# A change to a kernel

A Trainium2 kernel in raw Bass. Each change is traced through the code before it is run; then its result is given, and at the end why.

## The inputs

From the reference program:

~~~python
D_MODEL = 1024
BATCH = 1
SEQ = 512
DEPTH = 2
GRID_W = 64
CTX_LEN = 256
N_MIXERS = 2
N_ATTN_LAYERS = (DEPTH + N_MIXERS - 1) // N_MIXERS
N_RET_LAYERS = DEPTH // N_MIXERS
HEAD_DIM = 64
N_HEADS = D_MODEL // HEAD_DIM
N_KV_HEADS = N_HEADS // 4
GQA_GROUP = N_HEADS // N_KV_HEADS
WINDOW = 128
ATTN_BLOCK = 128
ATTN_PROJ = (N_HEADS + 2 * N_KV_HEADS) * HEAD_DIM
RET_HEADS = D_MODEL // 256
RET_QK_DIM = D_MODEL // RET_HEADS
RET_V_DIM = 2 * D_MODEL // RET_HEADS
RET_VWIDTH = 2 * D_MODEL
RET_CHUNK = 128
RET_PROJ = 2 * D_MODEL + 2 * RET_VWIDTH
D_FF = -(-8 * D_MODEL // (3 * 256)) * 256
ROPE_BASE = 10000.0
EPS = 1e-6
NEG_INF = -1e30
N_GROUPS = 4
GROUP_W = D_MODEL // N_GROUPS
HEADS = 4
HEAD_DIM_2 = GROUP_W // HEADS
CHUNK = 128
DIFF_QK = HEAD_DIM_2 // 2
ROT_HALF = DIFF_QK // 2
ROPE_THETA = 10000.0
Q_BLOCK = 128
D_FF_2 = 2816
G_AU, G_AV, G_BX, G_BB, G_BC, G_CF, G_DQ, G_DK, G_DV = range(9)
IN_COLS = 9 * GROUP_W
KV_COL0 = G_DK * GROUP_W
def setup_inputs(seed=0):
    out = dict(first_inputs(seed))
    for name, value in second_inputs(seed + 1).items():
        if name != "x":
            out[name + "_2"] = value
    return out
def setup_inputs(seed=0):
    import zlib
    import numpy as np
    out = dict(_drawn_inputs(seed))
    spreads = {}
    factors = {'norm1_g': 6.986,
     'norm2_g': 5.839,
     'attn_q_norm': 8.0,
     'attn_k_norm': 8.0,
     'attn_sink': 8.0,
     'ret_gn_g': 8.0,
     'norm1_g_2': 5.331,
     'norm2_g_2': 26.606,
     'gmlp_bs_2': 64.0,
     'lambda_q1_2': 41.89,
     'lambda_k1_2': 5.937,
     'lambda_q2_2': 119.643,
     'lambda_k2_2': 8.0,
     'subln_g_2': 200.0,
     'final_g_2': 23.787,
     'gmlp_ws_2': 2.704}
    for name, (base, spread) in spreads.items():
        noise = np.random.default_rng([zlib.crc32(name.encode()), seed]).standard_normal(out[name].shape)
        drawn = base * np.exp(spread * noise) if base else spread * noise
        out[name] = jnp.asarray(drawn.astype(out[name].dtype))
    for name, factor in factors.items():
        out[name] = (out[name] * factor).astype(out[name].dtype)
    return out
~~~

## The kernel

This version passes the check below. Parts that the changes do not touch are left out, as marked.

~~~python
from contextlib import ExitStack
import concourse.bass as bass
from concourse import mybir
import numpy as np
ALU = mybir.AluOpType
ACT = mybir.ActivationFunctionType
F32 = mybir.dt.float32
F32R = mybir.dt.float32r
BF16 = mybir.dt.bfloat16
AX = mybir.AxisListType.X
P = 128
D = 1024
KT = D // P
S = 512
L = 256
T = S + L
# ... lines 17 to 33 left out
ALL = ((0, S, 0), (S, T, 1))
# ... lines 35 to 49 left out
    def up(self, name, event, by=1):
        h = self.handle(name)
        self.n[name] += by
        self.values[name, event] = self.n[name]
        return h, by
# ... lines 55 to 63 left out
def halves_order(l, ch):
    js = range(plain(l, ch), CHUNKS[l][ch])
    out = []
    for j in js:
        if j == js[0]:
            out += [(j, 1), (j, 2), (j, 6), (j, 7), (j, 5)]
        elif j < js[-1]:
# ... lines 71 to 96 left out
class Weights:
    def __init__(self):
        self.units, self.first = plan_units()
        self.keys, self.place, self.before, self.pairs = [], {}, {}, []
# ... lines 101 to 106 left out
        u = 0
        while u < len(self.units):
            if u in plain_to:
                l, ch = plain_to[u]
                up = self.first["up", l, ch]
                for j, i in halves_order(l, ch):
                    self.put((up + 2 * j, i), 1)
                self.pairs += range(u, self.first["down", l, ch], 2)
                u = self.first["down", l, ch]
            else:
                self.put(u, 2)
                u += 1
        self.order = {k: n for n, k in enumerate(self.keys)}
# ... lines 120 to 126 stand in the diff
        self.batch, done = {}, 0
        for n, key in enumerate(self.keys):
            end = max(done, n + 1)
            behind = self.narrow[key]
            while key not in in_norm and end < len(self.keys) and type(self.keys[end]) is int:
                b = self.before[self.keys[end]]
                if b is not None and (behind is None or self.order[b] > self.order[behind]):
                    break
                end += 1
            self.batch[key], done = self.keys[done:end], end
    def put(self, key, width):
        self.narrow_at += self.narrow_at % width
        s = self.narrow_at % 4
# ... lines 140 to 146 left out
        self.before[key] = max(held)[1] if held else None
# ... lines 148 to 162 left out
class Memory:
    def __init__(self, nc, ctx, W):
# ... lines 165 to 167 left out
        self.X = t("X", [P, KT, T])
        self.HH = t("HH", [P, KT, T], F32R)
        self.HI6 = self.top - 8 * T
        self.HL = t("HL", [P, KT, T], F32R)
# ... lines 172 to 184 left out
        self.ONE = t("ONE", [P, P])
# ... lines 186 to 189 left out
        self.PS = [ctx.enter_context(nc.psum_tensor(f"PS{b}", [P, 1024], F32)) for b in range(4)]
# ... lines 191 to 214 left out
        return self.WL[:, at:at + self.W.size(key)]
    def raw(self, key):
        if type(key) is int:
            return self.WR[key % 3][:, 0:self.W.size(key)]
        u, i = key
        if i in (3, 5, 6):
            return self.SF[(5, 6, 3).index(i)][:, :]
        tile, at = {1: (u, 0), 2: (u, H), 7: (u + 1, 0), 4: (u + 1, H)}[i]
        return self.WR[tile % 3][:, at:at + H]
    def first_ada(self, stage):
        self.AR0 = []
        for i, at in enumerate(FIRST_ADA):
            self.top = stage + at
# ... lines 228 to 233 stand in the diff
        self.XH = t("XH", [P, 3, 4, Q], F32R)
        split = self.top
        self.XL = t("XL", [P, 3, 4, Q], F32R)
        self.D2 = t("D2", [P, 5, 2, T], F32R)
        self.AT = [t(f"AT{i}", [P, D]) for i in range(2)]
        wide = self.top
        self.CB = t("CB", [P, 2, D])
        self.SF = [t(f"SF{i}", [P, H]) for i in range(3)]
        self.top = split
        self.XF = t("XF", [P, 3, 4, Q])
        self.top = stage + 12 * 1024
        self.D1 = t("D1", [P, 2, 8, S], F32R)
        self.top = stage + 12 * 1024
        self.D3 = t("D3", [P, 8, 2, T], F32R)
        tiles = [self.D2 if l in HALVED else self.D3 if segments(l) == ALL else self.D1 for l in range(4)]
# ... lines 249 to 257 left out
        self.TT = [t(f"TT{i}", [P, T]) for i in range(5)]
        self.RS = t("RS", [P, T])
        self.RI = t("RI", [P, T])
# ... lines 261 to 365 left out
def segments(l):
    return ALL if l in (0, 2) else IMG
def groups(tag):
    if tag in ("1b", "3b", "final"):
        return (0, L, 0), (L, S, 0)
    return ALL if tag == "3a" else ALL[::-1]
# ... lines 372 to 382 left out
def square_place(M, tag, k):
    return M.SQ4[k - 4] if tag == "1b" else M.WK[k % 2]
# ... lines 385 to 395 left out
    return M.NORM[tag in ("1a", "2a", "3a", "final")][:2]
# ... lines 397 to 400 left out
    return M.NORM[tag in ("1a", "2a", "3a", "final")][2][(KT * g + k) % 5][:, 0:b - a]
def mean_place(ps, tag):
    return ps[0] if tag in ("1a", "2a", "3a") else ps[2]
QK = (8, 9, 0, 1, 2, 3, 4, 5, 6, 7)
# ... lines 405 to 459 left out
                at["up", ch, j] = tiles
# ... lines 461 to 470 left out
def tensor_program(PE, M, on, FIRST):
    PS, HH, HL, WH, WL = M.PS, M.HH, M.HL, M.hi, M.lo
    def product(u, dst, src, nk, segs, after=None, ready=None, between=None):
        PE.wait_ge(*on("w_lo", u))
        if after:
            PE.wait_ge(*on(*after))
        hi, lo = src
        for k in range(nk):
            if between:
                between(k)
            if ready:
                PE.wait_ge(*on(ready[0], (*ready[1:], k)))
            for i, (w, h) in enumerate(((WH, hi), (WH, lo), (WL, hi))):
                for a, b, _ in segs:
                    mm = PE.matmul(dst[:, a:b], w(u)[:, k * P:(k + 1) * P], h[:, k, a:b],
                                   start=(k == 0 and i == 0), stop=(k == nk - 1 and i == 2))
        mm.then_inc(*on.up("product", u))
    def product_tiles(u, dst, tiles, segs):
        for k in tiles:
            for i, (w, h) in enumerate(((WH, HH), (WH, HL), (WL, HH))):
# ... lines 491 to 495 left out
    def product_groups(u, dst, tag, between):
        for g, (a, b, _) in enumerate(groups(tag)):
            side = ((0, 2), *((k, k + 1) for k in range(2, KT - 2)), (KT - 2, KT))
            for k0, k1 in side if g == context_first(tag) else ((0, KT),):
                for v in range(2):
                    if g == 0 and k0 == 0:
                        PE.wait_ge(*on("w_lo", u + v))
                    for k in range(k0, k1):
                        between(g, v, k)
                        if v == 0:
                            PE.wait_ge(*on("h_lo", (tag, g, k)))
                        for i, (w, h) in enumerate(((WH, HH), (WH, HL), (WL, HH))):
# ... lines 508 to 524 left out
    def mean_part(tag, g, i):
        a, b, _ = groups(tag)[g]
        left = KT - alone(tag)
        PE.wait_ge(*(on("squared", (tag, alone(tag) + i - 1, g)) if i else on("square_summed", piece(tag, alone(tag) - 1, g))))
        t = square_place(M, tag, alone(tag) + i - 1)[:, a:b] if i else M.WK[2][:, a:b]
        mm = PE.matmul(mean_place(PS, tag)[:, a:b], M.ONE[:, :], t, start=(i == 0), stop=(i == left))
# ... lines 531 to 533 left out
        left = KT - alone(tag)
        last = len(tail_tiles(tag)[1])
        if g == 1 and v == 0 and k == 2:
            for i in range(left + 1 if context_first(tag) else left - last + 1):
                mean_part(tag, 0, i)
        if g == 1 and v == 0 and k == TAIL_AT and not context_first(tag):
            for i in range(left - last + 1, left + 1):
                mean_part(tag, 0, i)
    def beside_head(tag):
        def between(g, v, k):
            at = (3, 5) if context_first(tag) else (2, 3)
            if g == 0 and v == 0 and k in at:
                left = KT - alone(tag)
                last = len(tail_tiles(tag)[1])
# ... lines 548 to 554 stand in the diff
            for v in range(2):
                for k in range(k0, k1):
                    if v == 0:
# ... lines 558 to 563 stand in the diff
                                           start=(k == 0 and i == 0), stop=(k == KT - 1 and i == 2))
                if k1 == KT:
                    mm.then_inc(*on.up("product", u + v))
    def product_rows(u, nk, k0, width, tiles, dst, first, last, ready=None, paired=False, event=None, between=None, done=True):
        PE.wait_ge(*on("w_lo", u))
        for at in range(nk * len(tiles)):
            if between:
                between(at)
            k, m = (at // len(tiles), tiles[at % len(tiles)]) if ready else (at % nk, tiles[at // nk])
            if ready and m == tiles[0]:
                PE.wait_ge(*on(ready[0], (*ready[1:], k0 + k)))
            for i, (h, w) in enumerate(((HH, WH), (HH, WL), (HL, WH))):
                mm = PE.matmul(dst(m), h[:, k0 + k, m * P:(m + 1) * P], w(u)[:, k * width:(k + 1) * width],
                               start=(first and k == 0 and i == 0 and not (paired and m % 2)),
# ... lines 578 to 585 left out
            if half == 0 and before is not None:
                PE.wait_ge(*on("ada_copied", before))
            for q in range(4):
                mm = PE.matmul(M.acc[32 * q:32 * q + 32, :], M.CAC[:, l // 2, 4 * half + q, :], buf[half][:, q, :],
                               start=(half == 0), stop=(half == 1))
            mm.then_inc(*on.up("ada_sum", (l, nb, half)))
    def ada_turn(l, nb, ev):
        PE.wait_ge(*on("ada_copied", (l, nb)))
        for s in range(4):
            c = FIRST_PARTS[nb] * 8 + 2 * s
            mm = PE.matmul(M.tr[:, c:c + 2], ev[:, s * P:(s + 1) * P], M.SEL[:, :],
                           start=True, stop=True)
        mm.then_inc(*on.up("ada_turned", (l, nb)))
# ... lines 599 to 609 stand in the diff
        if k == 1:
            first_part(2)
# ... lines 612 to 618 stand in the diff
        if l == 0:
            PE.wait_ge(*on("o_lo", (5, 1)))
        if l:
            product_pair(u, PS, segs, ("mix_lo", l), between)
        for n in range(2 * (l > 0), KT - 2):
            product(u + n, PS[n % 2], (HH, HL), KT, segs, ("x_out", (l, n - 2)) if n > 1 else None)
        product_tail(u + KT - 2, (HH, HL), KT, f"{l}b", [("x_out", (l, n)) for n in (KT - 4, KT - 3)])
    def halves(l, ch):
        up, nj, c0 = FIRST["up", l, ch], CHUNKS[l][ch], start(l, ch)
        js = range(plain(l, ch), nj)
        moving = {1: (HH[:, 0:4, 0:Q], HL[:, 0:4, 0:Q]), 2: (HH[:, 4:8, 0:Q], HL[:, 4:8, 0:Q]),
                  3: (HH[:, 4:8, Q:T], HL[:, 4:8, Q:T]), 4: (HH[:, 0:4, Q:T], HL[:, 0:4, Q:T]),
                  5: (M.XH[:, 0], M.XL[:, 0]), 6: (M.XH[:, 1], M.XL[:, 1]), 7: (M.XH[:, 2], M.XL[:, 2])}
        for j, i in halves_order(l, ch):
# ... lines 633 to 637 left out
            if i == 1:
                if j - 2 in js:
                    PE.wait_ge(*(on("up_half", (l, jj - 2, 1)) if l == 0 else on("kept", (l, jj - 2, 3))))
                elif ch and s == 0:
                    PE.wait_ge(*on("x_down", (l, ch - 1, KT - 2)))
                elif ch == 0 and s:
# ... lines 644 to 646 left out
            if i == 7:
                if j - 2 in js:
                    PE.wait_ge(*on("joined", (l, jj - 2, 4)))
                elif ch:
# ... lines 651 to 668 left out
    def feed_forward(l):
        segs = segments(l)
        gate = "gate_taken" if l < 2 else "gate_taken_conv"
        D = M.DH[l], M.DL[l]
        for ch, nj in enumerate(CHUNKS[l]):
            up, down, c0 = FIRST["up", l, ch], FIRST["down", l, ch], start(l, ch)
            for j in range(plain(l, ch)):
# ... lines 676 to 678 left out
                elif ch:
# ... lines 680 to 685 left out
                product(up + 2 * j, gate_place(PS, jj), (HH, HL), KT, segs, free[0] if jj > 1 else None)
                product(up + 2 * j + 1, PS[1], (HH, HL), KT, segs, free[1])
# ... lines 688 to 701 left out
        u, nk, segs = FIRST["down", l, ch], CHUNKS[l][ch], segments(l)
# ... lines 703 to 716 left out
    def context_mean(k):
        if k == 5:
            PE.wait_ge(*on("context_squared", 0))
            PE.matmul(mean_place(PS, "2a")[:, S:T], M.ONE[:, :], M.WK[2][:, S:T], start=True, stop=True).then_inc(
                *on.up("mean_square", ("2a", 0)))
    def attention():
        u = FIRST["qkv"]
        buf = (flat(M.aV, 0, 8).rearrange("p (a n) -> p a n", a=4), M.aAR)
        def square_sum(p):
            PE.wait_ge(*on("q_squared", QK[p]))
            PE.wait_ge(*on("rms", ("q", QK[p - 1])) if p else on("table", "attention"))
            for a, b, _ in ALL:
                mm = PE.matmul(PS[2][:, a:b], M.aBD[:, :], M.aSQ[:, a:b], start=True, stop=True)
            mm.then_inc(*on.up("q_square_sum", QK[p]))
        def beside(p, at, squares_at, turn_at):
            if at == squares_at and p != 1:
# ... lines 733 to 739 stand in the diff
                    lambda k: beside(last, k, 3 if p == 3 else 2, 5))
            if p == 2:
                square_sum(1)
            ada_sum(0, A0 + QK[p], buf, (0, A0 + QK[p] - 1))
        for half in range(2):
            product_rows(u + 10 + half, 4, 4 * half, L, range(6), lambda m: v_place(PS, m), half == 0, half == 1, None, True,
                         (lambda m: ("v_rows", m // 2) if m in (1, 3) else None) if half else None,
                         None if half else lambda at: beside(9, at, 6, 14))
        PE.wait_ge(*on("aV", 1))
        for step in range(HEADS + LAG + 2):
            i = step
            if i < HEADS:
                b, n = i // 16, i % 16
                kh, ps = M.aK[:, 2 * (n // 8) + n % 2, :, :], PS[n % 2]
                if n == 0:
                    PE.wait_ge(*on("q_stacked", (b, 1)))
# ... lines 756 to 765 left out
            if 0 <= i < HEADS:
                PE.wait_ge(*on("a_prob", i))
                if i == 0:
                    PE.wait_ge(*on("aID", 0))
                    PE.wait_ge(*on("rms", ("q", QK[-1])))
# ... lines 771 to 791 left out
    def retention():
        for h in range(4):
# ... lines 794 to 797 left out
            product(u + 2, bank(PS, 0), (HH, HL), KT, IMG, out(2))
            product(u + 3, bank(PS, 2), (HH, HL), KT, IMG, out(3))
            product(u + 4, bank(PS, 1), (HH, HL), KT, IMG)
            product(u + 5, bank(PS, 3), (HH, HL), KT, IMG)
# ... lines 802 to 817 left out
            if h < 3:
                product(u + 10, bank(PS, 0), (HH, HL), KT, IMG, ("rV_raw", (h, 4)))
# ... lines 820 to 840 left out
            product(u + 11, bank(PS, 2), (HH, HL), KT, IMG, ("rV_raw", (h, 5)), None,
                    lambda k: variance() if k == (4 if h < 3 else 0) else None)
            if h < 3:
                product(u + 12, PS[3], (HH, HL), KT, ALL)
                product(u + 13, PS[2], (HH, HL), KT, ALL, ("r_gated", (h, 3)))
# ... lines 846 to 873 left out
    def mixers(l):
        segs = segments(l)
# ... lines 876 to 881 left out
        for g, tiles in enumerate((range(4, 6), range(4)) if l == 2 else (range(4),)):
            for v in range(2):
                product_rows(u + v, 4, 4 * v, L, tiles, place, v == 0, v == 1, ("h_lo", f"{l}a", g), True, None,
                             image_mean if g == 0 and v == 0 else None, l == 3 or g == 1)
        mixed = [PS[3], PS[2]]
        for p in range(ROWS_AT):
            z = MIX[p]
            if z == 12 and l == 3:
                PE.wait_ge(*on("h_lo", ("3a", 1, KT - 1)))
# ... lines 891 to 899 left out
            product(u + mix_place(p), PS[p % 2], (HH, HL), KT, segs if z < 12 else ALL,
# ... lines 901 to 925 left out
        def fourier(step):
# ... lines 927 to 929 left out
            elif step == 1:
                for m in (2, 3):
                    features(m, ("dft_copied", (l, m - 2)))
            elif step in (2, 3):
# ... lines 934 to 938 left out
            elif step == 4 and n > S:
                for m in (4, 5):
                    features(m, ("mix_lo", (l, m, 0)))
            elif step == 5 and n > S:
# ... lines 943 to 999 left out
    for nb in range(2):
        first_part(nb)
        ada_turn(0, nb, M.EV0)
    attention()
    project(0, ALL)
# ... lines 1005 to 1012 left out
def scalar_program(AC, M, on, FIRST, W):
    PS, X, HH, MOD = M.PS, M.X, M.HH, M.MOD
    COPY, SQUARE, IDENT, EXP = ACT.Copy, ACT.Square, ACT.Identity, ACT.Exp
    def refill(place):
        for u in W.batch.get(place, ()):
            refill_one(u)
    def refill_one(u):
        if type(u) is int:
            AC.wait_ge(*on(f"load{u % 3}", u))
        elif u[1] in (3, 5, 6, 7):
            AC.wait_ge(*on("w_sum", u))
        else:
            tile = u[0] + (u[1] == 4)
            AC.wait_ge(*on(f"load{tile % 3}", tile))
# ... lines 1027 to 1029 left out
    def ada_copy(l, nb, ev):
        AC.wait_ge(*on("ada_sum", (l, nb, 1)))
        if nb:
            AC.wait_ge(*on("ada_turned", (l, nb - 1)))
        AC.activation(ev, M.acc, COPY).then_inc(*on.up("ada_copied", (l, nb)))
    def rsqrt(tag, dst, var, tmp, ready):
        AC.wait_ge(*on(*ready))
        AC.activation(dst, var, ACT.Abs_reciprocal_sqrt, bias=M.EPSC[:, 0:1]).then_inc(*on.up("rsqrt", tag))
        AC.wait_ge(*on("rsqrt", tag))
        AC.activation(tmp, dst, SQUARE, scale=0.5 ** 0.5).then_inc(*on.up("rsqrt_half", tag))
    def square(tag, k, n):
        AC.activation(M.WK[k % 2][:, 0:n], X[:, k, 0:n], SQUARE).then_inc(*on.up("squared", (tag, k)))
    def squares(tag, n, tiles):
        for k in tiles:
            if k > 1:
                AC.wait_ge(*on("square_summed", (tag, k - 2)))
# ... lines 1046 to 1053 stand in the diff
            t = M.TT[k % 5]
            AC.wait_ge(*on("h_scaled", ("0a", 0, k)))
            for a, b, j in ALL:
                i = AC.activation(t[:, a:b], t[:, a:b], IDENT, bias=MOD[:, 0, k, j:j + 1], scale=M.SCL[:, 0, 0, k, j:j + 1])
            i.then_inc(*on.up("h_whole", k))
            AC.wait_ge(*on("h_whole", k))
            AC.activation(HH[:, k, :], t[:, :], COPY).then_inc(*on.up("h_hi", ("0a", 0, k)))
    def tail_square(tag, k, g):
        a, b, _ = groups(tag)[g]
        if tag != "1b":
            AC.wait_ge(*on("square_summed", piece(tag, k - 2, g)))
        AC.activation(square_place(M, tag, k)[:, a:b], X[:, k, a:b], SQUARE).then_inc(*on.up("squared", (tag, k, g)))
    def root(tag, g):
        a, b, _ = groups(tag)[g]
        RI, RS = norm_tiles(M, tag)
        rsqrt((tag, g), RI[:, a:b], mean_place(PS, tag)[:, a:b], RS[:, a:b], ("mean_square", (tag, g)))
    def high(tag, l, which, g, tiles):
        a, b, j = groups(tag)[g]
        for k in tiles:
            AC.wait_ge(*on("h_scaled", (tag, g, k)))
            AC.activation(HH[:, k, a:b], scaled_tile(M, tag, g, k), IDENT,
# ... lines 1075 to 1137 left out
    def whole(tag, l, pieces):
        for g, k in pieces:
            a, b, j = groups(tag)[g]
            AC.wait_ge(*on("h_lo", (tag, g, k)))
            AC.activation(M.TF[:, k, a:b], M.TF[:, k, a:b], IDENT, bias=MOD[:, l, 24 + k, j:j + 1]).then_inc(
                *on.up("h_whole", (tag, g, k)))
    def turned_high(l, n):
        AC.wait_ge(*on("t_raw", (l, n)))
        if n == 3:
            AC.wait_ge(*on("product", FIRST["up", l, 0] + 2 * plain(l, 0) - 1))
            dst, src = HH[:, 0:4, Q:T], M.TF[:, 4:8, 0:Q]
# ... lines 1149 to 1151 left out
    def halves(l, ch, ada):
        up, nj, c0 = FIRST["up", l, ch], CHUNKS[l][ch], start(l, ch)
# ... lines 1154 to 1157 left out
        def place(j):
            s = side(l, j, nj)
            return M.WK[2 * s], M.WK[2 * s + 1], half_banks(PS, s)
# ... lines 1161 to 1224 left out
    def feed_forward(l, ada, tag):
# ... lines 1226 to 1228 left out
        for ch, nj in enumerate(CHUNKS[l]):
            up, down, c0 = FIRST["up", l, ch], FIRST["down", l, ch], start(l, ch)
            for j in range(plain(l, ch)):
                jj, u, s = c0 + j, up + 2 * j, side(l, j, nj)
                SG, HF = M.WK[2 * s], M.WK[2 * s + 1]
# ... lines 1234 to 1273 left out
    def attention():
# ... lines 1275 to 1277 left out
            AC.wait_ge(*on("rope", 8 + half))
            AC.wait_ge(*on("rope_ctx", 8 + half))
            for g in range(2):
                own, other = slice(64 * g, 64 * g + 64), slice(64 - 64 * g, 128 - 64 * g)
                kg = M.aK[:, 2 * half + g, :, :]
                for i, (a, b) in enumerate(((0, L), (L, T))):
                    AC.activation(kg[own, 0, a:b], src[own, a:b], COPY).then_inc(*on.up("k_hi", (half, g, i)))
                    AC.activation(kg[other, 1, a:b], src[own, a:b], COPY).then_inc(*on.up("k_hi2", (half, g, i)))
        for p, n in enumerate(QK):
            raw = M.aRAW[p % 2]
            AC.wait_ge(*on("product", u + p))
            if p > 1:
                AC.wait_ge(*on("rope", QK[p - 2]))
            AC.activation(raw[:, :], PS[p % 2][:, 0:T], COPY).then_inc(*on.up("q_raw", n))
# ... lines 1292 to 1298 stand in the diff
            AC.wait_ge(*on("q_normed", n))
            if n in (6, 7):
                AC.wait_ge(*on("k_lo", (n - 6, 1, 1)))
                AC.wait_ge(*on("k_hi2", (n - 6, 1, 1)))
            dst = M.aQ[:, n, S:T] if n < 8 else M.aQ[:, n - 2, 0:L]
            AC.activation(dst, raw[:, S:T], COPY).then_inc(*on.up("rope_ctx", n))
            if p in (3, 4):
                key_high(p - 3)
        def stack(b, g):
            own = slice(64 * g, 64 * g + 64)
            dst = M.aQS[b % 2][:].rearrange("p (t g) n -> p g t n", g=2)
            if b > 1:
                AC.wait_ge(*on("a_scores", 16 * b - 17))
            AC.activation(dst[own, g], M.aQ[own, :, b * P:(b + 1) * P], COPY).then_inc(*on.up("q_hi", (b, g)))
        AC.wait_ge(*on("rope", QK[-1]))
# ... lines 1314 to 1322 left out
        AC.activation(M.LT[0], M.LT[1], EXP, scale=-1.0).then_inc(*on.up("decay_exp", 0))
        for step in range(HEADS + LAG + 4):
# ... lines 1325 to 1342 left out
            if i >= 0 and i % 2 == 0:
                b, t = i // 16, i % 16 // 2
                if t % 4 == 3:
                    AC.wait_ge(*on("a_values", i // 2))
                    AC.activation(HH[:, t - 3:t + 1, b * P:(b + 1) * P], bank(PS, 6 + t // 4).rearrange(
                        "p (a b) -> p a b", b=P), COPY).then_inc(*on.up("o_hi", (b, t // 4)))
    def retention():
# ... lines 1350 to 1357 left out
        for h in range(4):
# ... lines 1359 to 1401 left out
            for e in range(4):
                AC.wait_ge(*on("r_values", (h, e)))
                AC.activation(M.rSQ[:, e, :], bank(PS, RS_BANKS[e]), SQUARE).then_inc(*on.up("r_squared", (h, e)))
            if h == 3:
                refill(u + 12)
            rsqrt(("r", h), M.rVT[0][:, :], bank(PS, 1), M.rVT[1][:, :], ("r_var", h))
# ... lines 1408 to 1431 left out
    def mixers(l):
        segs = segments(l)
# ... lines 1434 to 1443 left out
        for q, t in enumerate((T1, T2)):
            mm = nt // 2
            AC.activation(t[:, 0:mm * L], flat(M.AV, q * mm, (q + 1) * mm), SQUARE).then_inc(*on.up("av_squared", (l, q)))
# ... lines 1447 to 1452 left out
        for p in range(ROWS_AT):
            z_copy(p)
            if p == 1:
                rsqrt(("av", l), M.MS[1][:, 0:4 * nt], M.MS[0][:, 0:4 * nt], M.MS[2][:, 0:4 * nt], ("av_mean", l))
# ... lines 1457 to 1471 left out
        def high(t, zt):
            AC.wait_ge(*on("product", u + 17))
            AC.wait_ge(*(on("sconv", (l, t - 2)) if t > 1 else on("mix_gated", (l, 0))))
            AC.activation(HH[:, t, 0:n], Z[:, zt, 0:n], COPY).then_inc(*on.up("mix_hi", (l, t)))
        def fourier(step):
# ... lines 1477 to 1481 left out
            elif step in (2, 3):
                t = step - 2
                AC.wait_ge(*on("dft_tokens", (l, 0, t)))
                AC.activation(HH[:, 4 + t, 0:S], bank(PS, 6 + t), COPY).then_inc(
                    *on.up("mix_hi", (l, 4 + t, 0) if n > S else (l, 4 + t)))
            elif step == 4 and n > S:
                for m in (4, 5):
                    features(m)
            elif step == 5 and n > S:
                for t in range(2):
                    AC.wait_ge(*on("dft_tokens", (l, S, t)))
                    AC.activation(HH[:, 4 + t, S:T], bank(PS, 6 + t)[:, 0:L], COPY).then_inc(*on.up("mix_hi", (l, 4 + t)))
# ... lines 1494 to 1521 left out
            if step in (2 * pace + 1, 5 * pace + 1):
                middle(step // (3 * pace))
            if step >= 6 * pace:
                fourier(step - 6 * pace)
        N = [*M.dP[0], M.dP[1][0]]
        AC.wait_ge(*on("d_out", (l, heads[-1][0])))
        for t in range(2):
            AC.activation(N[t][:, 0:n], M.OD[:, t, 0:n], SQUARE).then_inc(*on.up("o_squared", (l, t)))
        for t in range(2):
            rsqrt(("o", l, t), N[2 + t][:, 0:n], PS[2 + t][:, 0:n], N[t][:, 0:n], ("o_square_sum", (l, t)))
        for t in range(2):
            AC.wait_ge(*on("o_scaled", (l, t)))
            AC.activation(HH[:, 6 + t, 0:n], M.OD[:, t, 0:n], COPY).then_inc(*on.up("mix_hi", (l, 6 + t)))
# ... lines 1535 to 1551 stand in the diff
    norm("0b", 0, 1, lambda v, g: ("x_out", (0, KT - 2 + v, g)), FIRST["up", 0, 0])
    feed_forward(0, 1, "1a")
    norm("1a", 1, 0, lambda v, g: ("x_down", (0, LAST[0], KT - 2 + v, g)), FIRST["ret"])
    retention()
    norm("1b", 1, 1, lambda v, g: ("r_out", (3, 2 + v, g)), FIRST["up", 1, 0])
    feed_forward(1, 2, "2a")
    norm_image(FIRST["zin", 2])
    for l in (2, 3):
        n = segments(l)[-1][1]
        mixers(l)
        AC.wait_ge(*on("mix_lo", (l, 7)))
        project(l, f"{l}b", n)
        norm(f"{l}b", l, 1, lambda v, g: ("x_out", (l, KT - 2 + v, g)), FIRST["up", l, 0])
# ... lines 1565 to 1568 left out
def vector_program(VE, M, on, FIRST, W):
    PS, X, HH, HL, MOD, SCL = M.PS, M.X, M.HH, M.HL, M.MOD, M.SCL
    def refill(place):
        for u in W.batch.get(place, ()):
            refill_one(u)
# ... lines 1574 to 1602 left out
                i = VE.scalar_tensor_tensor((AT if j == len(cols) - 1 else PS[3])[:, :], AT[:, :], 1.0, M.CB[:, j, :],
                                            ALU.mult, ALU.mult, accum_out=MOD[:, l, v, j:j + 1])
            i.then_inc(*on.up("ada_taken", (l, v)))
    def ada_bias(l):
        VE.wait_ge(*on("ada_taken", ada_order(l - 1)[-1]))
        for j in range(2):
            n = NV if j in ada_columns(l, NV - 1) else 2 * KT
            i = VE.tensor_tensor(MOD[:, l, 0:n, j], MOD[:, l, 0:n, j], M.ADB[:, l, 0:n], ALU.add)
        step(i, ("mod", l, 0))
        scales(l, 0, 0, NV)
    def newton(tag, dst, var, tmp):
        VE.wait_ge(*on("rsqrt_half", tag))
        step(VE.scalar_tensor_tensor(tmp, var, EPS, tmp, ALU.add, ALU.mult), ("newton", tag))
# ... lines 1616 to 1621 stand in the diff
                VE.wait_ge(*on("h_lo", ("0a", 0, k - 5)))
            VE.tensor_tensor(M.TT[k % 5][:, :], X[:, k, :], M.RI[:, :], ALU.mult).then_inc(*on.up("h_scaled", ("0a", 0, k)))
        def finish(k0):
            VE.wait_ge(*on("small", 0))
            VE.wait_ge(*on("ada_turned", (0, 1 + k0 // 2)))
            tr = M.tr.rearrange("p (v j) -> p v j", j=2)
            for v in (k0, KT + k0):
                for j in range(2):
                    i = VE.tensor_tensor(MOD[:, 0, v:v + 4, j], tr[:, v:v + 4, j], M.ADB[:, 0, v:v + 4], ALU.add)
            step(i, ("mod", 0, ("first", k0)))
            for j in range(2):
                i = VE.scalar_tensor_tensor(SCL[:, 0, 0, k0:k0 + 4, j], MOD[:, 0, KT + k0:KT + k0 + 4, j], 1.0,
                                            M.GN[:, 0, 0, k0:k0 + 4], ALU.add, ALU.mult)
            step(i, ("scl", 0, ("first", k0)))
        def low(k):
            VE.wait_ge(*on("h_hi", ("0a", 0, k)))
            VE.tensor_tensor(HL[:, k, :], M.TT[k % 5][:, :], HH[:, k, :].bitcast(F32),
# ... lines 1639 to 1653 stand in the diff
    def root(tag, g):
        a, b, _ = groups(tag)[g]
        RI, RS = norm_tiles(M, tag)
        newton((tag, g), RI[:, a:b], mean_place(PS, tag)[:, a:b], RS[:, a:b])
    def scaled(tag, l, which, g, k):
        a, b, j = groups(tag)[g]
        RI, _ = norm_tiles(M, tag)
        at = KT * g + k
        if at > 4 and not kept(tag):
            VE.wait_ge(*on("h_lo", (tag, (at - 5) // KT, (at - 5) % KT)))
        VE.scalar_tensor_tensor(scaled_tile(M, tag, g, k), X[:, k, a:b], SCL[:, l, which, k, j:j + 1], RI[:, a:b],
                                ALU.mult, ALU.mult).then_inc(*on.up("h_scaled", (tag, g, k)))
    def low(tag, l, which, g, k):
        a, b, j = groups(tag)[g]
        VE.wait_ge(*on("h_hi", (tag, g, k)))
        VE.scalar_tensor_tensor(HL[:, k, a:b], scaled_tile(M, tag, g, k),
                                MOD[:, l, 24 * which + k, j:j + 1], HH[:, k, a:b].bitcast(F32),
                                ALU.add, ALU.subtract).then_inc(*on.up("h_lo", (tag, g, k)))
    def norm(tag, l, which, update, c):
# ... lines 1673 to 1676 left out
        if context_first(tag):
            scaled(*at, 0, 0)
            scaled(*at, 0, 1)
            low(*at, 0, 0)
            scaled(*at, 0, 2)
            low(*at, 0, 1)
            update(0, 1)
            scaled(*at, 0, 3)
            low(*at, 0, 2)
            refill(c)
            for k in range(4, KT - 1):
                scaled(*at, 0, k)
                low(*at, 0, k - 1)
            update(1, 1)
            scaled(*at, 0, KT - 1)
# ... lines 1692 to 1697 left out
        scaled(*at, 0, 0)
        update(0, 1)
        scaled(*at, 0, 1)
        refill(c)
        low(*at, 0, 0)
        scaled(*at, 0, 2)
# ... lines 1704 to 1706 left out
        scaled(*at, 0, 3)
        low(*at, 0, 2)
        for k in range(4, 7):
            scaled(*at, 0, k)
            low(*at, 0, k - 1)
        root(tag, 1)
        scaled(*at, 0, 7)
        low(*at, 0, 6)
        scaled(*at, 1, 0)
        low(*at, 0, 7)
        for k in range(1, KT):
            if tag == "3a" and k in (1, 5):
                refill(c + 2 + k // 5)
            scaled(*at, 1, k)
            low(*at, 1, k - 1)
        low(*at, 1, 7)
    def norm_part(tag, l, which, g, tiles):
        for k in range(len(tiles) + 1):
            if k < len(tiles):
                scaled(tag, l, which, g, tiles[k])
# ... lines 1727 to 1733 left out
    def last_norm():
        def scale(g, tiles):
            a, b, _ = groups("final")[g]
            for k in tiles:
                VE.scalar_tensor_tensor(X[:, k, a:b], X[:, k, a:b], M.FG[:, k:k + 1], norm_tiles(M, "final")[0][:, a:b], ALU.mult,
                                        ALU.mult).then_inc(*on.up("final", (k, g)))
        update = down_tail(3, "final")
# ... lines 1741 to 1749 left out
    def down(l, ch, m, segs, src):
        VE.wait_ge(*on("product", FIRST["down", l, ch] + m))
        for a, b, j in segs:
            i = VE.scalar_tensor_tensor(X[:, m, a:b], src[:, a:b], MOD[:, l, 40 + m, j:j + 1], X[:, m, a:b], ALU.mult, ALU.add)
        i.then_inc(*on.up("x_down", (l, ch, m)))
    def down_tail(l, tag):
        def update(v, g):
# ... lines 1757 to 1759 left out
            VE.scalar_tensor_tensor(X[:, m, a:b], tail_place(PS, tag, v, g), MOD[:, l, 40 + m, j:j + 1], X[:, m, a:b],
                                    ALU.mult, ALU.add).then_inc(*on.up("x_down", (l, LAST[l], m, g)))
        return update
    def out_tail(l):
        def update(v, g):
# ... lines 1765 to 1767 left out
            VE.scalar_tensor_tensor(X[:, n, a:b], tail_place(PS, f"{l}b", v, g), MOD[:, l, 16 + n, j:j + 1], X[:, n, a:b],
                                    ALU.mult, ALU.add).then_inc(*on.up("x_out", (l, n, g)))
        return update
    def retention_tail(v, g):
        a, b, _ = groups("1b")[g]
        VE.wait_ge(*(on("product", FIRST["ret"] + 62 + v) if g else on("tail", ("1b", v))))
        for e in range(2):
            f = 4 + 2 * v + e
            i = VE.scalar_tensor_tensor(X[:, f, a:b], PS[v][:, 512 * g + L * e:512 * g + L * e + L], MOD[:, 1, 16 + f, 0:1],
                                        X[:, f, a:b], ALU.mult, ALU.add)
        i.then_inc(*on.up("r_out", (3, 2 + v, g)))
    def project(l, segs):
        u = FIRST["out", l]
        for n in range(KT - 2):
            VE.wait_ge(*on("product", u + n))
            for a, b, j in segs:
                i = VE.scalar_tensor_tensor(X[:, n, a:b], PS[n % 2][:, a:b], MOD[:, l, 16 + n, j:j + 1], X[:, n, a:b],
# ... lines 1785 to 1792 left out
        dst, a, b = ((M.XF[:, 0], M.TF[:, 0:4, Q:T], M.TF[:, 0:4, 0:Q]), (M.X2[:, :, :], M.TF[:, 4:8, Q:T], M.XF[:, 0]),
                     (M.XF[:, 2], M.TF[:, 4:8, Q:T], M.TF[:, 0:4, Q:T]),
                     (M.TF[:, 4:8, 0:Q], M.TF[:, 4:8, 0:Q], M.X2[:, :, :]))[n]
# ... lines 1796 to 1798 left out
    def turned_low(l, n):
        VE.wait_ge(*on("t_hi", (l, n)))
        if n == 3:
            dst, src, hi = HL[:, 0:4, Q:T], M.TF[:, 4:8, 0:Q], HH[:, 0:4, Q:T]
# ... lines 1803 to 1805 left out
    def weight_sum(u, i):
        up, gate, SF, before = M.WR[u % 3], M.WR[(u + 1) % 3], M.SF, W.pair_before[u]
# ... lines 1808 to 1811 left out
        if i == 5:
            VE.wait_ge(*on(f"load{(u + 1) % 3}", u + 1))
            a, b, op = gate[:, 0:H], gate[:, H:2 * H], ALU.add
        else:
            VE.wait_ge(*on(f"load{u % 3}", u))
# ... lines 1817 to 1820 left out
    def halves(l, ch, ada):
        up, nj, c0 = FIRST["up", l, ch], CHUNKS[l][ch], start(l, ch)
        js, order, segs = range(plain(l, ch), nj), halves_order(l, ch), segments(l)
# ... lines 1824 to 1827 left out
        def place(j):
            s = side(l, j, nj)
            return M.WK[2 * s], M.WK[2 * s + 1], half_banks(PS, s)
# ... lines 1831 to 1847 left out
        def conv_multiply(j):
            SG, HF, _ = place(j)
# ... lines 1850 to 1915 left out
                ada_tiles(l, slots["up", ch, j])
# ... lines 1917 to 1928 left out
    def feed_forward(l, ada):
        segs = segments(l)
        n = segs[-1][1]
        slots = ada_slots(l) if ada is not None else {}
        for ch, nj in enumerate(CHUNKS[l]):
            up, first, c0 = FIRST["up", l, ch], FIRST["down", l, ch], start(l, ch)
            for j in range(plain(l, ch)):
                jj, u, s = c0 + j, up + 2 * j, side(l, j, nj)
                SG, HF = M.WK[2 * s], M.WK[2 * s + 1]
# ... lines 1938 to 1955 left out
                    ada_tiles(l, slots["up", ch, j][:1])
# ... lines 1957 to 1979 left out
                    ada_tiles(l, slots["up", ch, j][1:])
# ... lines 1981 to 2000 left out
                    ada_bias(ada)
    def attention():
        u = FIRST["qkv"]
        VE.wait_ge(*on("table", "attention"))
        def key_low(half):
            src = M.aQ[:, 6 + half, :]
            for g in range(2):
                own, other = slice(64 * g, 64 * g + 64), slice(64 - 64 * g, 128 - 64 * g)
                kg = M.aK[:, 2 * half + g, :, :]
                for i, (a, b) in enumerate(((0, L), (L, T))):
                    hi = kg[own, 0, a:b].bitcast(F32)
                    VE.wait_ge(*on("k_hi", (half, g, i)))
                    VE.tensor_tensor(kg[own, 1, a:b], src[own, a:b], hi, ALU.subtract)
# ... lines 2014 to 2020 stand in the diff
            VE.wait_ge(*on("q_normed", n))
            if p:
                VE.wait_ge(*on("rope", QK[p - 1]))
            step(VE.stream_shuffle(M.aT2[:, :], raw[:, 0:S], list(range(16, 32)) + list(range(16))), ("q_swapped", n))
            VE.tensor_tensor(raw[:, 0:S], raw[:, 0:S], M.aCOS[:, :], ALU.mult)
            step(VE.tensor_tensor(M.aT2[:, :], M.aT2[:, :], M.aSIN[:, :], ALU.mult), ("q_sin", n))
            if n in (6, 7):
                VE.wait_ge(*on("k_hi2", (n - 6, 1, 1)))
                VE.wait_ge(*on("k_lo", (n - 6, 1, 1)))
            dst = M.aQ[:, n, 0:S] if n < 8 else M.aQ[:, n - 2, L:T]
            VE.tensor_tensor(dst, raw[:, 0:S], M.aT2[:, :], ALU.add).then_inc(*on.up("rope", n))
            if p in (3, 4):
                key_low(p - 3)
# ... lines 2034 to 2039 left out
        VE.wait_ge(*on("rope", QK[-1]))
# ... lines 2041 to 2045 left out
        VE.wait_ge(*on("rope_ctx", QK[-1]))
# ... lines 2047 to 2051 left out
        for at in range(HEADS + LAG + 5):
# ... lines 2053 to 2073 left out
            if i >= 0 and i % 2 == 0:
                b, t = i // 16, i % 16 // 2
                if t % 4 == 3:
                    o = slice(t - 3, t + 1)
                    VE.wait_ge(*on("o_hi", (b, t // 4)))
                    VE.tensor_tensor(HL[:, o, b * P:(b + 1) * P], bank(PS, 6 + t // 4).rearrange("p (a b) -> p a b", b=P),
                                     HH[:, o, b * P:(b + 1) * P].bitcast(F32), ALU.subtract).then_inc(*on.up("o_lo", (b, t // 4)))
    def retention():
# ... lines 2082 to 2103 left out
        for h in range(4):
# ... lines 2105 to 2196 left out
            for n in range(4 if h < 3 else 2):
                half = n % 2
                VE.wait_ge(*on("product", o + n))
                for v in range(2):
                    f = 2 * n + v
                    i = VE.scalar_tensor_tensor(X[:, f, 0:S], PS[half][:, 512 * v:512 * v + 512], MOD[:, 1, 16 + f, 0:1],
                                                X[:, f, 0:S], ALU.mult, ALU.add)
                i.then_inc(*on.up("r_out", (h, n)))
                refill(o + 2 + n)
    def mixers(l):
        segs = segments(l)
# ... lines 2208 to 2288 left out
        def low(k, a, b, src, event):
            VE.wait_ge(*on("mix_hi", event))
            VE.tensor_tensor(HL[:, k, a:b], src, HH[:, k, a:b].bitcast(F32), ALU.subtract).then_inc(*on.up("mix_lo", event))
# ... lines 2292 to 2361 left out
    VE.memset(M.ONE[:, :], 1.0 / D)
# ... lines 2363 to 2366 left out
    project(0, ALL)
# ... lines 2368 to 2382 left out
def pool_program(PO, M, on, dram):
    X, WK = M.X, M.WK
    def squares(tag, n):
        PO.memset(WK[2][:, 0:n], 0.0).then_inc(*on.up("square_summed", (tag, -1)))
# ... lines 2387 to 2390 left out
        for event, a, b, k in pieces:
            PO.wait_ge(*on("squared", event))
            PO.wait_ge(*on("square_summed", done))
            PO.tensor_tensor(WK[2][:, a:b], WK[2][:, a:b], WK[k % 2][:, a:b], ALU.add).then_inc(*on.up("square_summed", event))
# ... lines 2395 to 2403 left out
    def feed_forward(l):
        PO.wait_ge(*(on("t_lo", (l, 3)) if l in HALVED else on("h_lo", (f"{l}b", 1, KT - 1))))
        for n in range(len(ada_order(l))):
            modulation(l, n)
    def context_square(k):
        SUM = WK[2][:, S:T]
        if k == 0:
            PO.wait_ge(*on("x_load", 1))
            PO.tensor_tensor(SUM, X[:, 0, S:T], X[:, 0, S:T], ALU.mult).then_inc(*on.up("context_step", 0))
            return
        t = WK[k % 2][:, S:T]
        if k > 2:
            PO.wait_ge(*on("context_step", (k - 2, 1)))
        PO.tensor_tensor(t, X[:, k, S:T], X[:, k, S:T], ALU.mult).then_inc(*on.up("context_step", (k, 0)))
# ... lines 2418 to 2448 left out
        segs = segments(l)
# ... lines 2450 to 2455 left out
def sync_program(SP, M, on, FIRST, W, dram, out):
    def load(u):
        if u >= len(W.units):
            return
        tensor, i, n = W.units[u]
        if u > 2:
            for use in W.last_uses(u - 3):
                SP.wait_ge(*on(*use))
        SP.dma_start(M.WR[u % 3][:, 0:n], dram[tensor][i]).then_inc(*on.up(f"load{u % 3}", u, 16))
    def ada(l, nb, half, buf, after=None):
# ... lines 2466 to 2470 left out
        for t, src in loads:
            SP.dma_start(t, src).then_inc(*on.up("table", name, 16))
    def feed_forward(l):
        for ch in range(len(CHUNKS[l])):
            for u in range(FIRST["up", l, ch], FIRST["down", l, ch] + KT):
                load(u + 3)
    xt = dram["xt"].rearrange("p (k t) -> p k t", k=KT)
    for q in range(4):
        SP.dma_start(M.X[:, 2 * q:2 * q + 2, :], xt[:, 2 * q:2 * q + 2, :]).then_inc(*on.up(f"x_load{q}", 0, 16))
    buf = [t[:, :, :] for t in M.AR0]
    for nb in range(A0):
        for half in range(2):
            ada(0, nb, half, buf[2 * nb:2 * nb + 2])
# ... lines 2484 to 2489 stand in the diff
    buf = (M.aV[:, :, :].rearrange("p (a b) n -> p a (b n)", b=2), M.aAR[:, :, :])
    for n in range(12):
        part = {0: 0}.get(n, n - 2 if 2 < n < 10 else None)
# ... lines 2493 to 2500 stand in the diff
    SP.wait_ge(*on("ada_sum", (0, NA - 1, 1)))
    for t, src in ((M.aSK[:, :], dram["sink"]), (M.aMK[:, 0:P], dram["mask"][:, 3 * P:4 * P]),
                   (M.aMK[:, 4 * P:5 * P], dram["mask"][:, 5 * P:6 * P])):
        SP.dma_start(t, src).then_inc(*on.up("mask", 0, 16))
    SP.dma_start(M.aID[:, :], dram["ident"]).then_inc(*on.up("aID", 0, 16))
    u = FIRST["out", 0]
    for n in range(KT):
        load(u + n + 3)
    SP.wait_ge(*on("o_lo", (5, 1)))
    feed_forward(0)
    u = FIRST["ret"]
    for h in range(4):
        for n in range(16):
            if n == 2:
# ... lines 2515 to 2520 left out
                if h == 1:
                    SP.wait_ge(*on("h_lo", ("1a", 1, KT - 1)))
                    SP.dma_start(M.X[:, :, S:T], dram["xc2"].rearrange("p (k t) -> p k t", k=KT)).then_inc(*on.up("x_load", 1, 16))
                SP.dma_start(M.rDS, dram["dist"]).then_inc(*on.up("r_dist_load", h, 16))
            load(u + 16 * h + n + 3)
    SP.wait_ge(*on("r_out", (3, 3, 1)))
    feed_forward(1)
    for l in (2, 3):
        u = FIRST["zin", l]
        for n in range(4):
            load(u + n + 3)
# ... lines 2532 to 2538 left out
        for n in range(4, 18):
            load(u + n + 3)
# ... lines 2541 to 2548 left out
        for n in range(KT):
            load(u + n + 3)
# ... lines 2551 to 2553 left out
    for g, (a, b, _) in enumerate(groups("final")):
        for k in range(KT):
            SP.wait_ge(*on("final", (k, g)))
            SP.dma_start(out[k][:, a:b], M.X[:, k, a:b]).then_inc(*on.up("stored", 0, 16))
# ... lines 2558 to 2694 left out
~~~

## The check

Each version is built for the chip and then run in the instruction-level simulator with its race detector on. The run must end, and the outputs must be finite and agree with the reference within bounds. A version can fail by a data race, a semaphore race, a deadlock, NaN or inf, wrong values, a read of memory that it has not written, or a refusal by the build. The simulator fills memory that was never written with NaN and refuses most reads of bytes that still belong to an earlier tile. The race detector takes semaphore waits and drains, with what follows from them, as order. Queue order serves between TensorE's matmuls and transposes, except in the row-tile case below; on another engine it does not order a compute instruction's write after an earlier compute instruction's read, whatever the distance. It also counts as data races, when nothing orders them, two engines on one PSUM bank and 32-partition quadrant, reads included; two matmuls from different row tiles of one tiling mode into one bank and quadrant; and two Pool instructions in which different Q7 cores both read or both write the same 16 partitions, the cores being counted from each operand's start partition. A wait on an engine's compute instruction covers its earlier compute instructions. Most reads of SBUF or PSUM bytes last written under another tensor's name are refused, padding included.

## Change 1, to the kernel above

~~~diff
--- before.py
+++ after.py
@@ -120,7 +120,7 @@
         self.pair_before = {u: self.pairs[n - 1] if n else None for n, u in enumerate(self.pairs)}
         self.together()
     def together(self):
-        in_norm = {0, 1}
+        in_norm = {0, 1, 2}
         for key in (("up", 0, 0), "ret", ("up", 1, 0), ("zin", 2), ("up", 2, 0), ("up", 3, 0)):
             in_norm |= {self.first[key], self.first[key] + 1}
         in_norm |= set(range(self.first["zin", 3], self.first["zin", 3] + 4))
@@ -228,6 +228,8 @@
             self.AR0.append(self.tile(f"AR0{i}", [P, 4, 512]))
         self.top = stage + FIRST_ADA[1] + 4 * 2048
         self.EV0 = self.tile("EV0", [P, 512])
+    def first_square(self, k):
+        return self.WK[k] if k < 3 else self.TT[k - 3]
     def feed_forward(self):
         t, stage = self.tile, self.top
         self.WK = [t(f"WK{i}", [P, T]) for i in range(4)]
@@ -548,7 +550,7 @@
                 for i in range(left - last + 1) if k == at[0] else range(left - last + 1, left + 1):
                     mean_part(tag, 1, i)
         return between
-    def product_pair(u, dst, segs, ready, between=None):
+    def product_pair(u, dst, segs, ready, between=None, amid=None):
         for v in range(2):
             PE.wait_ge(*on("w_lo", u + v))
         for k0, k1 in (*((k, k + 1) for k in range(KT - 2)), (KT - 2, KT)):
@@ -558,6 +560,8 @@
                         if between:
                             between(k)
                         PE.wait_ge(*on(ready[0], (*ready[1:], k)))
+                    elif amid:
+                        amid(k)
                     for i, (w, h) in enumerate(((WH, HH), (WH, HL), (WL, HH))):
                         for a, b, _ in segs:
                             mm = PE.matmul(dst[v][:, a:b], w(u + v)[:, k * P:(k + 1) * P], h[:, k, a:b],
@@ -599,11 +603,11 @@
     def before_part(l, nb):
         return (l, nb - 1) if nb else (l - 1, NA - 1) if l else None
     def first_mean_square():
-        for k in range(KT):
-            PE.wait_ge(*on("squared", ("0a", k)))
+        for k in range(0, KT, 2):
+            PE.wait_ge(*on("x_square_pair", k))
             for a, b, _ in ALL:
-                mm = PE.matmul(PS[2][:, a:b], M.ONE[:, :], M.WK[k % 4][:, a:b], start=(k == 0), stop=(k == KT - 1))
-            mm.then_inc(*on.up("x_square_sum", k))
+                mm = PE.matmul(PS[2][:, a:b], M.ONE[:, :], M.first_square(k)[:, a:b], start=(k == 0), stop=(k == KT - 2))
+        mm.then_inc(*on.up("x_square_sum", 0))
     def first_part(nb):
         ada_sum(0, nb, M.AR0[2 * nb:2 * nb + 2], before_part(0, nb))
     def beside_first(k):
@@ -612,7 +616,8 @@
         if k == 2:
             ada_turn(0, 2, M.EV0)
             first_part(3)
-        if k == 3:
+    def amid_first(k):
+        if k == 2:
             ada_turn(0, 3, M.EV0)
     def project(l, segs, between=None):
         u = FIRST["out", l]
@@ -733,7 +738,7 @@
                 square_sum(p)
             if at == turn_at and p > 1:
                 ada_turn(0, A0 + QK[p], M.aKF)
-        product_pair(u, PS, ALL, ("h_lo", "0a", 0), beside_first)
+        product_pair(u, PS, ALL, ("h_lo", "0a", 0), beside_first, amid_first)
         for p in range(2, 10):
             last = p - 1 if p > 2 else 0
             product(u + p, PS[p % 2], (HH, HL), KT, ALL, ("q_squared", QK[p - 2]) if p > 3 else None, None,
@@ -1046,8 +1051,10 @@
             square(tag, k, n)
     def first_norm():
         for k in range(KT):
+            if k == 3:
+                ada_copy(0, 2, M.EV0[:, :])
             if k == 4:
-                ada_copy(0, 2, M.EV0[:, :])
+                refill(2)
                 ada_copy(0, 3, M.EV0[:, :])
             if k % 4 == 0:
                 AC.wait_ge(*on("step", ("scl", 0, ("first", k))))
@@ -1292,7 +1299,8 @@
             if p:
                 AC.wait_ge(*on("rms", ("q", QK[p - 1])))
             AC.activation(M.aSQ[:, :], PS[p % 2][:, 0:T], SQUARE).then_inc(*on.up("q_squared", n))
-            refill(u + p + 2)
+            if p:
+                refill(u + p + 2)
             if n < 8:
                 ada_copy(0, A0 + n, M.aKF[:, 0:512])
             rsqrt(("q", n), M.aRI[:, :], PS[2][:, 0:T], M.aSQ[:, :], ("q_square_sum", n))
@@ -1535,17 +1543,15 @@
     for k in range(KT):
         if k % 2 == 0:
             AC.wait_ge(*on(f"x_load{k // 2}", 0))
-        if k > 3:
-            AC.wait_ge(*on("x_square_sum", k - 4))
-        AC.activation(M.WK[k % 4][:, :], X[:, k, :], SQUARE).then_inc(*on.up("squared", ("0a", k)))
+        AC.activation(M.first_square(k)[:, :], X[:, k, :], SQUARE).then_inc(*on.up("squared", ("0a", k)))
     AC.wait_ge(*on("c_zero", 0))
     AC.wait_ge(*on("c_load", 0))
     AC.activation(M.CAC[:, :, :, 0:2], M.CIN[:, :, :, :], ACT.Silu).then_inc(*on.up("c_ready", 0))
-    rsqrt("0a", M.RI[:, 0:T], PS[2][:, 0:T], M.RS[:, 0:T], ("x_square_sum", KT - 1))
+    rsqrt("0a", M.RI[:, 0:T], PS[2][:, 0:T], M.RS[:, 0:T], ("x_square_sum", 0))
     ada_copy(0, 0, M.EV0[:, :])
+    ada_copy(0, 1, M.EV0[:, :])
     refill(0)
     refill(1)
-    ada_copy(0, 1, M.EV0[:, :])
     first_norm()
     attention()
     project(0, "0b", T)
@@ -1616,6 +1622,10 @@
         VE.scalar_tensor_tensor(dst, tmp, 1.5, dst, ALU.subtract, ALU.mult, reverse0=True).then_inc(*on.up("rms", tag))
         VE.wait_ge(*on("rms", tag))
     def first_norm():
+        for k in range(0, KT, 2):
+            VE.wait_ge(*on("squared", ("0a", k + 1)))
+            VE.tensor_tensor(M.first_square(k)[:, :], M.first_square(k)[:, :], M.first_square(k + 1)[:, :],
+                             ALU.add).then_inc(*on.up("x_square_pair", k))
         newton("0a", M.RI[:, 0:T], PS[2][:, 0:T], M.RS[:, 0:T])
         def scaled(k):
             if k > 4:
@@ -1639,15 +1649,15 @@
                              ALU.subtract).then_inc(*on.up("h_lo", ("0a", 0, k)))
         scaled(0)
         scaled(1)
+        finish(0)
         refill(0)
         refill(1)
-        finish(0)
-        for k in range(2, 5):
-            scaled(k)
         for k in range(4):
             low(k)
-            if k < 3:
-                scaled(5 + k)
+            scaled(2 + k)
+        scaled(6)
+        refill(2)
+        scaled(7)
         finish(4)
         for k in range(4, KT):
             low(k)
@@ -2014,7 +2024,8 @@
                     VE.tensor_tensor(kg[other, 0, a:b], src[own, a:b], hi, ALU.subtract).then_inc(*on.up("k_lo", (half, g, i)))
         for p, n in enumerate(QK):
             raw, gain = M.aRAW[p % 2], M.aQG[:, n // 8:n // 8 + 1]
-            refill(u + p + 2)
+            if p:
+                refill(u + p + 2)
             newton(("q", n), M.aRI[:, :], PS[2][:, 0:T], M.aSQ[:, :])
             VE.wait_ge(*on("q_raw", n))
             VE.scalar_tensor_tensor(raw[:, :], raw[:, :], gain, M.aRI[:, :], ALU.mult, ALU.mult).then_inc(*on.up("q_normed", n))
@@ -2484,6 +2495,7 @@
         if nb == 1:
             load(0)
             load(1)
+    load(2)
     table("attention", ((M.aCOS[:, :], dram["cos64"]), (M.aSIN[:, :], dram["sin64"]), (M.aBD[:, :], dram["bd64"]),
                         (M.aQG[:, :], dram["qkgain"])))
     u = FIRST["qkv"]
@@ -2493,8 +2505,6 @@
         if part is not None:
             for half in range(2):
                 ada(0, A0 + part, half, buf, (0, A0 + part - 1))
-        if n == 0:
-            load(2)
         load(u + n + 3)
     SP.wait_ge(*on("rope", QK[-1]))
     SP.wait_ge(*on("rope_ctx", QK[-1]))
~~~

### Trace

1. The hunks in order.
- `in_norm = {0, 1, 2}`: unit 2 no longer gathers later units into its refill batch.
- `first_square(k)`: WK[0..2] for k = 0..2, TT[0..4] for k = 3..7.
- `product_pair` gains `amid`, called for v = 1 before the matmuls.
- `first_mean_square`: four matmul groups into PS[2] instead of eight, waits on `x_square_pair`, one increment `x_square_sum` 0.
- `ada_turn(0, 3)` moves from k = 3, v = 0 to k = 2, v = 1.
- ACT `first_norm`: `ada_copy(0, 2)` at k = 3, `refill(2)` and `ada_copy(0, 3)` at k = 4.
- ACT attention: `refill(u + p + 2)` is skipped at p = 0.
- ACT opening: squares go to `first_square(k)`, the `x_square_sum` waits go; `ada_copy(0, 1)` precedes the refills.
- VE `first_norm`: pair adds, `finish(0)` earlier, new scaled/low order, `refill(2)` between `scaled(6)` and `scaled(7)`.
- VE attention: no refill at p = 0.
- SP: `load(2)` precedes the attention table.

2. Squares and sums. Pair 0 is WK0 += WK1, pair 2 is WK2 += TT0, pair 4 is TT1 += TT2, pair 6 is TT3 += TT4. VE waits `squared` k + 1, which covers the earlier ACT write of k. PE reads WK0, WK2, TT1, TT3, the places that were summed. Starts are at k = 0 and stop at k = 6, so all eight squares are counted once. All operands are F32 in SBUF, legal for an add and for the moving operand.

3. Is TT free again when `scaled(0)` writes TT[0]? VE's newton waits `rsqrt_half`, ACT's rsqrt waited `x_square_sum` 0, and PE reached that after `x_square_pair` 6. The chain covers every add and matmul. Whether a `CIN` tile shares TT's bytes is in left-out lines.

4. TT rotation in the new order. Low(0), scaled(2), low(1), scaled(3), low(2), scaled(4), low(3), scaled(5): TT[0] is rewritten for k = 5, and `if k > 4` waits h_lo 0. Scaled(6) waits h_lo 1, scaled(7) waits h_lo 2; both are issued already. ACT needs only h_scaled k and scl ("first", 0 or 4). Finish(4) waits `ada_turned` (0, 3), before low(4).

5. Does finish(4) close a cycle? `ada_turn(0, 3)` runs on PE at k = 2, v = 1 and needs `ada_copied` (0, 3). ACT gives that at k = 4, before its wait on scl ("first", 4), once `ada_sum` (0, 3) and `ada_turned` (0, 2) exist. PE gives both at k = 2, v = 0, which needs only h_lo 2. `ada_copy(0, 2)` at ACT k = 3 needs `first_part(2)`, made at PE k = 1 after h_lo 1. VE's low(1) needs h_hi 1, which ACT has done by then. Low(3) needs h_hi 3, after ACT's k = 3 copy; PE's k = 1 step does not need it. No cycle there.

6. Can `refill(2)` stand that early? It must not need product 0, because product 0 needs h_lo 7, issued later on VE. The place rule is partly left out: `put` shows `s = self.narrow_at % 4`, while `together` compares `self.before` with a separate `self.narrow`. If the real store holds three whole units, `before[2]` is None and `before[3]` is 0. Then the old batch of 2 was [2, 3], and the new `in_norm` entry is exactly what keeps 3 out. Batch 3 becomes [3, 4], used at p = 1, after products 0 and 1. That reading fits the hunk. With only two whole places it would be a deadlock instead, but the new entry would then have no purpose.

7. Which orders went with the moved refill? `product(u, dst, ...)` begins with `PE.wait_ge(*on("w_lo", u))` and then an optional `after`. For p = 2 the call passes `("q_squared", QK[p - 2]) if p > 3 else None`, so `after` is None, and dst is `PS[2 % 2]` = PS[0]. `product_pair(u, PS, ...)` put product 0 in PS[0] too. ACT reads it twice at p = 0: `AC.activation(raw[:, :], PS[p % 2][:, 0:T], COPY)` and `AC.activation(M.aSQ[:, :], PS[p % 2][:, 0:T], SQUARE)`.

8. In the old code ACT issued `refill(2)` directly after that SQUARE, so the weight event w_lo 2 came behind the ACT refill, and PE's wait on it also covered both PS[0] reads. Now ACT refills 2 in `first_norm` at k = 4 and VE finishes it before `scaled(7)`. By the time product 0 completes, w_lo 2 is already met.

9. Does anything else hold product 2 at k = 0? `ready` is None. `between` is `beside(last, k, 3 if p == 3 else 2, 5)` with last = 0; `if at == squares_at and p != 1` fires `square_sum(0)`, with its wait on `q_squared` 8, only at k = 2. At k = 0 and k = 1, twelve matmuls (three products, two segments, two k) into PS[0] are issued, the first with start=True. PE's last earlier wait is h_lo 7, which precedes product 0's completion and so says nothing of ACT's attention reads. The `amid` turn waits `ada_copied` (0, 3), earlier still. No wait orders PE's write after ACT's COPY or SQUARE of PS[0]. The PSUM page of the Trainium skill also makes a TensorE write beside a ScalarE read in one bank and quadrant a collision.

10. Product 3 into PS[1]: PE runs `if p == 2: square_sum(1)` first, which waits `q_squared` QK[1], so those reads are covered. From p = 4 on, `after` is explicit. Only p = 2 lost its order.

11. Remaining places. `load(2)` has no waits, as u > 2 is false; WR[2] against the AR0 tiles rests on left-out layout. `ada_copy(0, 1)` before the refills still waits `ada_turned` (0, 0), which PE gives in its opening loop without needing weights.

12. Weighing. The PS[0] write of product 2 against ACT's reads of product 0 is unordered on every schedule. The refill placement could deadlock only under a layout that the diff argues against. The forecast is a data race in PSUM, on PS[0], at the start of attention.

Verdict before the run: it fails with a data race (chance of passing: 6 in 100).

### Result

The version failed with a data race.

~~~text
PsumBankConflict: PSUM bank conflict (core 0): Activation READ(PS0) and the earlier PE WRITE(PS0) both use PSUM bank 0, partitions 0-31, and nothing orders them: the earlier instruction is PE instruction #159 and engine Activation is only synchronized with PE instructions through #140.
Prior Instruction I-407 :  PE Matmult out=[dt.float32@PS0_set:[[1024, 128], [1, 512]]] in=[dt.float32r@HH_50_set+768:[[6144, 128], [1, 512]], dt.float32r@WH_56_set+2176:[[3072, 128], [1, 128]]] start_tensor_calc=False stop_tensor_calc=False tile_size=(128, 128) tile_position=(0, 0) 
Current Instruction I-19300 : ACT Activation wait:S[product]>=1 out=[dt.float32@aR0_83_set:[[768, 128], [1, 768]]] in=[dt.float32@PS0_set:[[1024, 128], [1, 768]], 0, 1, 0] func=ActivationFunctionType.Copy  update:S[q_raw]++1
~~~

## Trying a fix

Step 9 found it. Activation's `q_raw` COPY of PS0 is synchronized through PE #140, product 0's end; #141 to #152 finish product 1. PE #159 is product 2's first matmul at k = 1 (HH+768, WH+2176). Product 2 must wait for `q_squared` 8, as its siblings do.

~~~diff
--- before.py
+++ after.py
@@ -742,5 +742,5 @@
         for p in range(2, 10):
             last = p - 1 if p > 2 else 0
-            product(u + p, PS[p % 2], (HH, HL), KT, ALL, ("q_squared", QK[p - 2]) if p > 3 else None, None,
+            product(u + p, PS[p % 2], (HH, HL), KT, ALL, ("q_squared", QK[p - 2]) if p != 3 else None, None,
                     lambda k: beside(last, k, 3 if p == 3 else 2, 5))
             if p == 2:
~~~

At p = 2 PE now waits for `q_squared` 8 before its first write to PS[0], so both ACT reads come first. ACT needs only product 0 for them, so the wait closes no cycle; p = 3 stays covered by `square_sum(1)`. The early refill of unit 2 stays. The remaining risk is a second fault hidden behind this one, likely in memory shared by tiles of left-out lines, such as TT or the stores of WR[2]. Chance of passing: 85 in 100.

The patched version passed the check.

The pass confirms that one missing wait made the version fail; the patched version was not run on a chip. The patch cures the fault, giving up only the overlap of product 2's k = 0 and k = 1 with ACT's two reads. An earlier `square_sum(0)` would also supply the wait. "as its siblings do" is false for p = 3, which passes None and relies on `square_sum(1)`. The forecast's TT and `WR[2]` risks were guesses at left-out lines.

## Why change 1 failed

The check's rule decides: two engines on one PSUM bank and quadrant must be ordered, reads included, and the queue order that serves between TensorE's matmuls and transposes (except in the row-tile case) does not order PE's write against ACT's reads. Before the change, `w_lo` 2 came behind an ACT refill issued after both reads (its exact lines are left out). On a chip the race can raise a collision, and the early write may destroy data that ACT has not read.

The trace in hindsight. The trace's forecast was right, by the real cause; steps 7 to 9 decided it.

Step 4, "ACT needs only h_scaled k and scl", is false: ACT also waits `h_whole`, and the copies and `refill(2)` at k = 3 and 4 have waits of their own.

Step 5, "needs only h_lo 2" and "after h_lo 1", are false: `between(k)` stands before the `h_lo` k wait, so these need `h_lo` 1 and `h_lo` 0. Its conclusion holds.

Step 6 guessed three whole places; the WH row of 3072, three times 1024, bears it out. The deadlock that it thought possible did not occur in the patched version, whose pass also settles the doubts on `CIN` and `WR[2]` for the simulator. Step 8 leaned on left-out refill lines.

To carry over. When a weight refill is moved earlier, list what the matmul's wait on that weight also ordered, especially the previous readers of its PSUM destination, and check that each is still ordered before the first matmul that writes there.
